# A change to a kernel

A Trainium2 kernel in raw Bass. Each change is traced through the code before it is run; then its result is given, and at the end why.

## The inputs

From the reference program:

~~~python
D_MODEL = 1024
BATCH = 1
SEQ = 512
DEPTH = 2
GRID_W = 64
CTX_LEN = 256
HEAD_DIM = 64
MIX_HALF = D_MODEL // 2
N_MOD = 9
D_FF = ((8 * D_MODEL // 3 + 127) // 128) * 128
EPS = 1e-6
ROPE_THETA = 10000.0
NEG = -1e30
N_EVEN = (DEPTH + 1) // 2
N_ODD = DEPTH // 2
A_HEADS = MIX_HALF // HEAD_DIM
A_KV_HEADS = A_HEADS // 4
WINDOW = 128
A_BLOCK = 128
A_W = A_HEADS * HEAD_DIM
A_KV = A_KV_HEADS * HEAD_DIM
B_GROUPS = MIX_HALF // HEAD_DIM
B_CHUNK = 128
B_W = B_GROUPS * HEAD_DIM
EVEN_SPLIT = [A_W, A_W + A_KV, A_W + 2 * A_KV, A_W + 2 * A_KV + B_W]
EVEN_IN = A_W + 2 * A_KV + 2 * B_W
EVEN_MIX = A_W + B_W
POOL_WINDOWS = (2, 4, 8, 16)
C_GROUPS = len(POOL_WINDOWS)
C_W = MIX_HALF
C_GROUP_W = C_W // C_GROUPS
D_HEADS = MIX_HALF // HEAD_DIM
D_W = D_HEADS * HEAD_DIM
NA_ROWS = 8
NA_COLS = 16
ODD_SPLIT = [C_W, C_W + D_W, C_W + 2 * D_W]
ODD_IN = C_W + 3 * D_W
ODD_MIX = C_W + D_W
DEPTH_2 = 1
HEAD_DIM_2 = 128
DN_HEADS = D_MODEL // 256
CONV_WIDTH = 4
CHUNK = 64
def setup_inputs(seed=0):
    out = dict(first_inputs(seed))
    for name, value in second_inputs(seed + 1).items():
        if name != "x":
            out[name + "_2"] = value
    return out
def setup_inputs(seed=0):
    import zlib
    import numpy as np
    out = dict(_drawn_inputs(seed))
    spreads = {}
    factors = {'ctx': 2.836,
     'a_q_gain': 8.0,
     'a_k_gain': 8.0,
     'a_sink': 8.0,
     'b_v_gain': 7.67,
     'b_bias': 3.44,
     'c_scale': 2.851,
     'd_q_gain': 8.0,
     'd_k_gain': 8.0,
     'd_rpb': 8.0,
     'norm_w_2': 5.685,
     'dn_dt_bias_2': 8.0,
     'dn_norm_w_2': 8.0,
     'q_norm_w_2': 8.0,
     'k_norm_w_2': 8.0}
    for name, (base, spread) in spreads.items():
        noise = np.random.default_rng([zlib.crc32(name.encode()), seed]).standard_normal(out[name].shape)
        drawn = base * np.exp(spread * noise) if base else spread * noise
        out[name] = jnp.asarray(drawn.astype(out[name].dtype))
    for name, factor in factors.items():
        out[name] = (out[name] * factor).astype(out[name].dtype)
    return out
~~~

## The kernel

This version passes the check below. Parts that the changes do not touch are left out, as marked.

~~~python
import concourse.bass as bass
from concourse import mybir
import math
import numpy as np
from contextlib import ExitStack
P = 128
D = 1024
KD = D // P
TX, TC = 512, 256
T = TX + TC
TZ = T + 2
ZROW = T + 64
# ... lines 13 to 34 left out
class Stage:
    def __init__(self, name, tiles, chunks, mode):
        self.name, self.tiles, self.chunks, self.mode = name, tiles, chunks, mode
        self.segs = SEGS[mode]
        self.parts = PARTS_OF["x" if mode == "own_x" else "full" if mode == "full+" else mode]
        self.tokens = T if mode.startswith("full") else TX
        self.biased = mode.endswith("+")
        self.origin = 512 - HALF if mode.startswith("full") else 0
        self.n, self.pitch, self.alone = [], 1024, False
class Tile:
    def __init__(self, n, stage, k):
        self.n, self.stage, self.k = n, stage, k
        self.words = {"ada": 2 * 512, "mod": D}.get(stage.name, stage.chunks * P)
        self.slot, self.free, self.p = None, None, None
def plan():
    stages = []
    for f in range(4):
        for i, (_, pairs) in enumerate(PARTS):
            stages += [Stage(f"ffn{f}_up{i}", 2 * pairs, KD, "full+" if f < 3 else "x"),
                       Stage(f"ffn{f}_down{i}", KD, pairs, "full" if f < 3 else "own_x")]
        if f == 0:
            stages += [Stage("ev_qkv", 7, KD, "full+"), Stage("ev_uv", 8, KD, "full+"),
                       Stage("ev_out", 8, KD, "full")]
            stages[-2].alone = True
# ... lines 59 to 66 stand in the diff
               Stage("br_swa", 8, 4, "own_x"), Stage("out", 8, KD, "x")]
    for s in second:
        s.pitch = 512
    return stages + second
def stream(stages):
    ada, mods = Stage("ada", ADA_START, 2, "own_x"), Stage("mod", sum(MODS.values()), KD, "own_x")
    tiles, left = [], 0
    def add(stage):
        tile = Tile(len(tiles), stage, len(stage.n))
        stage.n.append(tile.n)
        tiles.append(tile)
    for _ in range(ADA_START):
        add(ada)
    for s in stages:
        if s.name.endswith("up0"):
            left = MODS.get(s.name[:4], 0)
        for k in range(s.tiles):
            if left and not (s.name.endswith("up0") and k < 4):
                add(mods)
                left -= 1
            add(s)
    for p, tile in enumerate(x for x in tiles if x.stage is not mods):
# ... lines 89 to 91 left out
def build(nc, t):
# ... lines 93 to 95 left out
    ST = {s.name: s for s in STAGES}
# ... lines 97 to 100 left out
    with ctx:
# ... lines 102 to 106 left out
        def sb(name, at, shape, dt=f32):
# ... lines 108 to 146 left out
        nmx = small("nmx", [4])
        rsum = small("rsum", [4])
# ... lines 149 to 153 left out
        psum = ctx.enter_context(nc.psum_tensor("psum", [P, 4096], f32))
# ... lines 155 to 210 left out
        for i, n_ in enumerate(names):
# ... lines 212 to 226 left out
        for i, n_ in enumerate(names):
# ... lines 228 to 258 left out
        w_hi, w_lo, tile_done, drained = S("w_hi"), S("w_lo"), S("tile_done"), S("drained")
        silu_done, gate_scaled = S("silu_done"), S("gate_scaled")
        DR, SILU, last_in, slot = {}, {}, {}, 1
        for tile in PROD:
            slot = 0 if tile.stage.alone else 1 - slot
# ... lines 264 to 268 left out
            if slot in last_in:
                last = last_in[slot]
                if last.n in DR:
                    tile.free = (drained, DR[last.n])
# ... lines 273 to 292 left out
        def all_drained(stage):
            return DR[stage.n[-1]]
        def acc(n, a, b):
            at = TILES[n].slot * TILES[n].stage.pitch + TILES[n].stage.origin
# ... lines 297 to 324 left out
        def split_hi(act, n):
# ... lines 326 to 331 left out
        def split_lo(dve, n):
# ... lines 333 to 341 left out
        def chunk_products(stage, n, q, xh, xl):
            at = TILES[n].slot * stage.pitch
            for j, (w, x) in enumerate(((wh, xh), (wh, xl), (wl, xh))):
# ... lines 345 to 354 left out
        def products(pe, stage, xh, xl, ready=None, side=None, then=None, own_ready=None, freed=None, first=0):
            if ready:
                first = 2
                pair = stage.n[0:2]
                for q in range(stage.chunks):
                    ready(q)
                    for n in pair:
# ... lines 362 to 380 left out
        def act_tiles(act, stage, use=None):
            for k, n in enumerate(stage.n):
                for m in MODS_BEFORE[n]:
                    split_hi(act, m + AHEAD)
                split_hi(act, n + AHEAD)
                if use:
                    use(n, k)
        def dve_tiles(dve, stage, use):
            for k, n in enumerate(stage.n):
                for m in MODS_BEFORE[n]:
                    split_lo(dve, m + AHEAD)
                split_lo(dve, n + AHEAD)
                use(n, k)
        def drain_row(dve, stage, n, dst, lead=0):
# ... lines 395 to 404 left out
            ins.then_inc(drained, 1)
# ... lines 406 to 413 left out
        def residual(dve, stage, gate, n, k):
# ... lines 415 to 422 left out
            last.then_inc(drained, 1)
# ... lines 424 to 486 left out
        def next_operand(act, k, stage):
            def use(n, c):
                act.wait_ge(drained, DR[n])
# ... lines 490 to 492 left out
        def squares_of(act, k, stage):
            def use(n, c):
                act.wait_ge(drained, DR[n])
# ... lines 496 to 515 left out
        def norm_roots(act, k):
            act.wait_ge(n_sum, k + 1)
            at = norm_first(k)
            nc.scalar.activation(rf[:, at:T], psum[:, NPS + at:NPS + T], ACT.Sqrt,
                                 bias=eps_c[:, 0:1], scale=1.0 / D).then_inc(n_sd, 1)
# ... lines 521 to 545 left out
        def norm_act(act, k, tokens, scale, bias):
            act.wait_ge(n_sum, k + 1)
            nc.scalar.activation(ncol[:, 0:tokens // P], psum[:, NSUM:NSUM + tokens // P], ACT.Sqrt,
                                 bias=eps_c[:, 0:1], scale=1.0 / D).then_inc(n_sd, 1)
            act.wait_ge(mod_done, MOD_OF_NORM[k])
            for c in range(KD):
                act.wait_ge(n_t, c + 1)
                nc.scalar.activation(scr[:, c % 2, 0:tokens], scr[:, c % 2, 0:tokens], ACT.Identity,
                                     bias=bias(c, 0), scale=scale(c, 0)).then_inc(n_zf, 1)
# ... lines 555 to 580 left out
        def ffn_parts(f):
            return [(ST[f"ffn{f}_up{i}"], ST[f"ffn{f}_down{i}"], f * NJ + at) for i, (at, _) in enumerate(PARTS)]
        def ffn_pe(pe, f):
# ... lines 584 to 586 left out
            for up, down, pairs in ffn_parts(f):
                if pairs > f * NJ:
                    products(pe, up, zh, zl)
                elif f < 3:
# ... lines 591 to 594 left out
        def ffn_act(act, f):
# ... lines 596 to 598 left out
            for up, down, pairs in ffn_parts(f):
                def silu(n, j):
# ... lines 601 to 608 left out
                    else:
                        act.wait_ge(gate_scaled, pairs + j // 2 + 1)
                        for g, _, _, a in up.parts:
                            part = to[:, a:a + (TX, TC)[g]]
                            last = nc.scalar.activation(part, part, ACT.Silu,
                                                        bias=gshift[:, j // 2 % 2, g:g + 1])
# ... lines 615 to 617 left out
        def ffn_dve(dve, f):
# ... lines 619 to 622 left out
            for up, down, pairs in ffn_parts(f):
                def hidden(n, j):
# ... lines 625 to 648 left out
                    ins.then_inc(drained, 1)
                    dve.wait_ge(drained, DR[n])
# ... lines 651 to 681 left out
        def c_rows_pool(pool, times):
            if times:
                pool.wait_ge(tile_done, done(EO.n[0]))
                pool.wait_ge(drained, DR[EO.n[0]])
# ... lines 686 to 691 left out
        def mod_rows(dve, n):
# ... lines 693 to 701 left out
            for g in range(both):
                last = nc.vector.scalar_tensor_tensor(w if g == both - 1 else psum[:, MOD_AT:MOD_AT + D], w, 1.0,
                                                      cb[:, g, :], ALU.mult, ALU.mult,
                                                      accum_out=mod[:, layer, kind, c + i, g:g + 1])
# ... lines 706 to 711 left out
        def mod_finish(dve, layer, kind, c, both, ins):
# ... lines 713 to 718 left out
            elif kind in (2, 8):
# ... lines 720 to 803 left out
        def start_act(act):
# ... lines 805 to 808 left out
            for a in (0, 2, 4):
# ... lines 810 to 812 left out
                nc.scalar.activation(xsq[:, 0, :], xin[:, a, :], ACT.Square, accum_out=ssx[:, a:a + 1]).then_inc(x_sq, 1)
# ... lines 814 to 830 left out
            split_hi(act, ADA_START)
            operand_hi(act, 0, 3)
            split_hi(act, ADA_START + 1)
# ... lines 834 to 838 left out
        def start_dve(dve):
# ... lines 840 to 843 left out
            for a in (1, 3, 5):
# ... lines 845 to 847 left out
                nc.vector.scalar_tensor_tensor(xsq[:, 1, :], xin[:, a, :], 1.0, xin[:, a, :], ALU.mult, ALU.mult,
                                               accum_out=ssx[:, a:a + 1]).then_inc(x_sq, 1)
# ... lines 850 to 864 left out
            split_lo(dve, ADA_START)
            operand_lo(dve, 0, 3, scale)
            split_lo(dve, ADA_START + 1)
# ... lines 868 to 927 left out
        def head_roots(act, gr):
            act.wait_ge(hn_mm, gr.items[-1].k + 1)
            nc.scalar.activation(gr.rr[:, 0, 0:gr.total], psum[:, gr.sums:gr.sums + gr.total], ACT.Sqrt,
                                 bias=eps_c[:, 0:1], scale=gr.mean).then_inc(hn_sd, 1)
# ... lines 932 to 961 left out
        at_qk, at_s, at_e, at_p, at_t, at_pc, at_pv, at_o = [S("att_" + x) for x in
            ("scores", "scores_read", "exp", "probs", "transposed", "probs_t", "pv", "out")]
        O0, PT0 = 3072, 2048
        class Unit:
# ... lines 966 to 969 left out
            def probs(self, c, w):
                return self.s[:, self.i % 2, c:c + w]
# ... lines 972 to 977 left out
        def add_units(name, us):
            for i, u in enumerate(us):
# ... lines 980 to 982 left out
        def att_pe(pe, name, fill):
            us = units[name]
            for i in range(len(us) + 2):
                if i < len(us):
                    u = us[i]
                    if i >= 1:
                        pe.wait_ge(at_s, u.u)
# ... lines 990 to 992 left out
                if 1 <= i < len(us) + 1:
# ... lines 994 to 997 left out
                    for j in range(len(u.vals)):
                        last = nc.tensor.transpose(psum[:, PT0 + j * P:PT0 + (j + 1) * P],
                                                   u.probs(j * P, P), ident[:])
                    last.then_inc(at_t, 1)
                if i > 1:
                    u = us[i - 2]
                    pe.wait_ge(at_pc, u.u + 1)
                    if u.i >= 1:
                        pe.wait_ge(at_o, u.u)
                    for j, v in enumerate(u.vals):
# ... lines 1008 to 1011 left out
        def att_act(act, name, fill):
            us = units[name]
            for i in range(len(us) + 2):
# ... lines 1015 to 1021 left out
                if i < len(us):
                    u = us[i]
                    w, k = len(u.vals) * P, u.u % 4
                    act.wait_ge(at_s, u.u + 1)
                    nc.scalar.activation(u.probs(0, w), u.probs(0, w), ACT.Exp, bias=nmx[:, k:k + 1],
                                         accum_out=rsum[:, k:k + 1]).then_inc(at_e, 1)
                fill(ATT_FILLS[i])
        def att_dve(dve, name, fill):
            us = units[name]
            def scale_scores(u):
                w, k = len(u.vals) * P, u.u % 4
                dve.wait_ge(at_qk, u.u + 1)
                if u.i > 1:
                    dve.wait_ge(at_t, u.u - 1)
                for c, cw, m, scale in u.segs:
                    ins = nc.vector.scalar_tensor_tensor(u.probs(c, cw), u.scores(c, cw), scale, m,
                                                         ALU.mult, ALU.add)
                link(dve, "dve", ins)
                link(dve, "dve", nc.vector.reduce_max(nmx[:, k:k + 1], u.probs(0, w), AX.X))
                nc.vector.tensor_scalar(nmx[:, k:k + 1], nmx[:, k:k + 1], -1.0, None, ALU.mult).then_inc(at_s, 1)
            def divide(u):
                w, k = len(u.vals) * P, u.u % 4
                dve.wait_ge(at_e, u.u + 1)
                link(dve, "dve", nc.vector.reciprocal(rinv[:, k:k + 1], rsum[:, k:k + 1]))
                nc.vector.tensor_scalar(u.probs(0, w), u.probs(0, w), rinv[:, k:k + 1], None,
                                        ALU.mult).then_inc(at_p, 1)
            for i in range(len(us) + 2):
                if i < len(us):
                    scale_scores(us[i])
                fill(ATT_FILLS[i])
                if i < len(us):
                    divide(us[i])
                if i > 1:
                    u = us[i - 2]
                    dve.wait_ge(at_pv, u.u + 1)
                    nc.vector.tensor_copy(u.out, u.output()).then_inc(at_o, 1)
# ... lines 1058 to 1070 left out
        class Along:
            def __init__(self, *stages):
                self.units = [(s, k, q) for s in stages for k in range(s.tiles) for q in range(s.chunks)]
# ... lines 1074 to 1085 left out
        def even_pool(pool):
# ... lines 1087 to 1095 left out
            for i, u in enumerate(EUNITS):
# ... lines 1097 to 1100 left out
        class EvenUnit:
            def __init__(self, u, hd, n):
# ... lines 1103 to 1116 left out
                elif n in (1, 2):
                    self.masks = (self.scores(512, 3 * P).rearrange("p (a k) -> p a k", a=3)[:, 0:3:2, :],
                                  ev_mask[:].rearrange("p (a k) -> p a k", a=2))
                elif n < 4:
# ... lines 1121 to 1128 left out
            def probs(self):
                return ev_s[:, self.u % 2, 0:self.w]
# ... lines 1131 to 1165 left out
        def qk_square(act, i):
            row = KROW + i if i < 2 else QROW + i - 2
            act.wait_ge(drained, DR[EQ.n[row]])
# ... lines 1169 to 1171 left out
        def qk_root(act, i):
            act.wait_ge(e_sum, i + 1)
            if i < 2:
                nc.scalar.activation(er[:, 6 * i:6 * i + 6], psum[:, E_SUM + 6 * i:E_SUM + 6 * i + 6], ACT.Sqrt,
                                     bias=eps_c[:, 0:1], scale=1.0 / 64).then_inc(e_root, 1)
            else:
                c = 12 * i - 12
                nc.scalar.activation(er[:, c:c + 12], psum[:, E_SUM + c:E_SUM + c + 12], ACT.Sqrt,
                                     bias=eps_c[:, 2:3], scale=1.0).then_inc(e_root, 1)
# ... lines 1181 to 1202 left out
        def rotate(pe, j):
# ... lines 1204 to 1206 left out
            else:
                pe.wait_ge(drained, DR[EQ.n[row]])
# ... lines 1209 to 1238 left out
        def beside_act(act, run, i, count):
            row = lambda k: ev[:, VVROW + k, :]
            if i in DRAIN:
                k = DRAIN[i]
                act.wait_ge(drained, DR[EU.n[k]])
# ... lines 1244 to 1252 left out
            for s, k, q in run.take(count, True):
                if q == 0:
                    split_hi(act, s.n[k] + AHEAD)
# ... lines 1256 to 1264 left out
            if i == VV_ROOT:
                act.wait_ge(v_sum, 4)
                nc.scalar.activation(vr[:], psum[:, E_SUM + 64:E_SUM + 112], ACT.Sqrt,
                                     bias=eps_c[:, 0:1], scale=1.0 / 64).then_inc(e_root, 1)
        def beside_dve(dve, run, i, count):
# ... lines 1270 to 1282 left out
            for s, k, q in run.take(count, True):
                if q == 0:
                    split_lo(dve, s.n[k] + AHEAD)
# ... lines 1286 to 1328 left out
        def cat_hi(act, j):
# ... lines 1330 to 1332 left out
            else:
                act.wait_ge(at_o, 12 * (c - 4) + 12)
# ... lines 1335 to 1344 left out
        def even_pe(pe):
# ... lines 1346 to 1380 left out
            pe.wait_ge(drained, all_drained(EQ))
            pe.wait_ge(ev_mask_in, 16)
            def score(i):
                u = EUNITS[i]
                pe.wait_ge(zq_in, i + 2)
                if i == SECOND_S:
                    pe.wait_ge(drained, all_drained(EU))
                elif i:
                    pe.wait_ge(at_e, i if i < SECOND_S else i - 1)
# ... lines 1390 to 1396 left out
            def transposes(i):
# ... lines 1398 to 1401 left out
                for j in range(len(u.vals)):
                    last = nc.tensor.transpose(psum[:, E_PT + j * P:E_PT + (j + 1) * P],
                                               u.probs()[:, j * P:(j + 1) * P], ident[:])
                last.then_inc(at_t, 1)
            def values(i):
                u = EUNITS[i]
                pe.wait_ge(at_pc, i + 1)
                if i >= 1:
                    pe.wait_ge(at_o, i)
                for j, v in enumerate(u.vals):
# ... lines 1412 to 1437 left out
        def even_act(act):
# ... lines 1439 to 1451 left out
            for i in range(NE + 2):
                if i < NE:
                    u = EUNITS[i]
                    act.wait_ge(at_s, i + 1)
                    nc.scalar.activation(u.probs(), u.scores(u.c0, u.w), ACT.Exp, bias=nmx[:, u.k:u.k + 1],
                                         scale=er[:, u.factor:u.factor + 1],
                                         accum_out=rsum[:, u.k:u.k + 1]).then_inc(at_e, 1)
                    nc.scalar.activation(esink[:, u.k:u.k + 1], cols[:, SINK + u.hd:SINK + u.hd + 1], ACT.Exp,
                                         bias=nmx[:, u.k:u.k + 1]).then_inc(at_sink, 1)
# ... lines 1461 to 1466 left out
                if i >= 2:
                    u = EUNITS[i - 2]
                    act.wait_ge(at_pv, i - 1)
                    nc.scalar.activation(u.out, psum[u.r, E_OUT:E_OUT + P], ACT.Copy).then_inc(at_o, 1)
# ... lines 1471 to 1474 left out
            def squares_before(n, k):
                if k:
                    act.wait_ge(drained, DR[EO.n[k - 1]])
# ... lines 1478 to 1481 left out
            for c in range(KD):
                if c < KD - 1:
                    act.wait_ge(z_free, c + 1)
                else:
                    act.wait_ge(drained, DR[EO.n[c]])
                operand_hi(act, 2, c)
            square(act, 2, KD - 1, T)
        def even_dve(dve):
# ... lines 1490 to 1517 left out
            def divide(i):
                u = EUNITS[i]
                r = slice(u.k, u.k + 1)
                dve.wait_ge(at_sink, i + 1)
                link(dve, "dve", nc.vector.tensor_tensor(rsum[:, r], rsum[:, r], esink[:, r], ALU.add))
                link(dve, "dve", nc.vector.reciprocal(rinv[:, r], rsum[:, r]))
                nc.vector.tensor_scalar(u.probs(), u.probs(), rinv[:, r], None, ALU.mult).then_inc(at_p, 1)
            def maximum(i):
                u = EUNITS[i]
                m = nmx[:, u.k:u.k + 1]
# ... lines 1528 to 1531 left out
                nc.vector.tensor_scalar(m, m, er[:, 48 + u.factor:49 + u.factor], nsinks[:, u.hd:u.hd + 1],
                                        ALU.mult, ALU.min).then_inc(at_s, 1)
            dve.wait_ge(ev_mask_in, 16)
            for i in range(NE + 2):
                if SECOND_S <= i < NE:
                    maximum(i)
                if 1 <= i <= NE:
                    divide(i - 1)
# ... lines 1540 to 1546 left out
                if i - 1 in CAT_STEPS:
                    cat_lo(dve, CAT_STEPS[i - 1])
            cat_lo(dve, 7)
            dve.wait_ge(mod_done, 12)
            def out_tile(n, k):
                if k == KD - 1:
                    for c in range(4):
                        operand_lo(dve, 2, c, norm_scale(2))
                residual(dve, EO, lambda c, g: mod[:, 0, 5, c, g:g + 1], n, k)
                if k >= 2:
                    add_squares(dve, 2, k - 2, T)
            dve_tiles(dve, EO, out_tile)
            for c in range(4, KD):
                operand_lo(dve, 2, c, norm_scale(2))
            for c in (KD - 2, KD - 1):
                add_squares(dve, 2, c, T)
        OX, OKV0, OKV, OO = ST["od_in_x"], ST["od_in_kv0"], ST["od_in_kv"], ST["od_out"]
        od_loaded = S("od_loaded")
        nb_in = [S("nb_loaded0"), S("nb_loaded1")]
        q_padded = S("odd_query_padded")
# ... lines 1567 to 1574 stand in the diff
        def columns_first(ap):
# ... lines 1576 to 1584 stand in the diff
                if self.n < 3:
                    at, self.bias = self.n * P, nbias[:, self.hd % 2, 0:512]
                    self.keys = [(k[:, at:at + 256], 0, 256), (k[:, TX:T], 256, 256)]
                    tiles = (self.n, self.n + 1, 4, 5)
                else:
                    self.bias = nbias[:, self.hd % 2, 256:768]
                    self.keys = [(k[:, TX:T], 0, 256), (k[:, 0:P], 256, P), (k[:, 3 * P:TX], 256 + P, P)]
                    tiles = (4, 5, 0, 3)
                self.vals = [ovt[:, a, self.m * P:(self.m + 1) * P] for a in tiles]
                self.query = query_tile(ox[:, self.m if self.hd % 2 else 4 + self.m, :], self.n)
                if self.n < 3:
                    self.out = [(0, 64 + self.n * P, P)]
                else:
# ... lines 1598 to 1624 stand in the diff
        def roots(k):
            return 2 * k + 1
        def factors(k):
            return 2 * k + 2
        def turned(m, part):
            return 4 * m + 2 * part + 1
        def copied(m, part):
            return 4 * m + 2 * part + 2
        def kv_done(m, v):
            return DR[OKV0.n[v]] if m == 0 else DR[OKV.n[2 * m - 2 + v]]
        def odd_pool(pool):
            pool.wait_ge(tile_done, done(OX.n[0] - 1))
            pool.dma_start(wpool[:], t["wpool"]).then_inc(od_loaded, 16)
            pool.dma_start(pcnt[:], t["c_pcnt"]).then_inc(od_loaded, 16)
            for hd in range(2):
                pool.dma_start(nbias[:, hd % 2, :], t["nbias"][hd]).then_inc(nb_in[hd % 2], 16)
            pool.wait_ge(pool_mm, 4)
            for m in range(4):
                nc.gpsimd.memset(ox[0:64, m, :], 0.0)
# ... lines 1644 to 1647 left out
            for hd in range(2, 8):
                pool.wait_ge(at_s, OU0 + 4 * (hd - 1))
                pool.dma_start(nbias[:, hd % 2, :], t["nbias"][hd]).then_inc(nb_in[hd % 2], 16)
        def pool_sum(pe, g):
# ... lines 1652 to 1655 left out
            nc.tensor.matmul(psum[:, POOL_AT[g]:POOL_AT[g] + TX], wpool[:, g, :], ox[:, g, :],
                             start=True, stop=True).then_inc(pool_mm, 1)
        def pool_copy(act, g):
            act.wait_ge(pool_mm, g + 1)
            nc.scalar.activation(h[:, 2 * g:2 * g + 2, TX:T], psum[:, POOL_AT[g]:POOL_AT[g] + TX]
                                 .rearrange("p (a n) -> p a n", a=2), ACT.Copy,
                                 scale=cols[:, CS + g:CS + g + 1]).then_inc(pool_cp, 1)
        def q_square(act, m):
            act.wait_ge(drained, DR[OX.n[4 + m]])
# ... lines 1665 to 1667 left out
        def q_sum(pe, m):
            pe.wait_ge(o_sq, m + 1)
            for n in range(4):
                c = O_AUX + 8 * m + 2 * n
# ... lines 1672 to 1674 left out
        def k_square(act, m):
            act.wait_ge(drained, kv_done(m, 0))
# ... lines 1677 to 1680 left out
        def k_sum(pe, m):
# ... lines 1682 to 1686 left out
            for a in range(6):
                c = O_AUX + 2 * a
# ... lines 1689 to 1693 left out
        def od_root(act, k):
# ... lines 1695 to 1698 left out
            nc.scalar.activation(f, psum[:, O_AUX:O_AUX + f.shape[-1]], ACT.Sqrt,
                                 bias=eps_c[:, 0:1], scale=1.0 / 64).then_inc(o_factors, 1)
# ... lines 1701 to 1709 left out
        def odd_spread(pe, m, part):
# ... lines 1711 to 1714 left out
            for a in range(first, end):
                c = O_AUX + (a - first) * P
# ... lines 1717 to 1719 left out
        def odd_k_norm(dve, m, part):
# ... lines 1721 to 1723 left out
            nc.vector.scalar_tensor_tensor(k, k, cols[:, DK:DK + 1], psum[:, O_AUX:O_AUX + (end - first) * P],
                                           ALU.mult, ALU.mult).then_inc(o_kn, 1)
        def v_turn(pe, m, part):
            if part:
                pe.wait_ge(o_vals, copied(m, 0))
            else:
                pe.wait_ge(drained, kv_done(m, 1))
                pe.wait_ge(o_kn, 2 * m + 2)
            first, end = SPANS[part]
            for a in range(first, end):
                c = O_AUX + (a - first) * P
                last = nc.tensor.transpose(psum[:, c:c + P], okv[:, 4 + m, a * P:(a + 1) * P], ident[:])
            last.then_inc(o_vals, 1)
        def v_copy(act, m, part):
            act.wait_ge(o_vals, turned(m, part))
            first, end = SPANS[part]
            nc.scalar.activation(ovt[:, first:end, m * P:(m + 1) * P], psum[:, O_AUX:O_AUX + (end - first) * P]
# ... lines 1741 to 1753 left out
        def odd_cat_hi(act, c):
            if c == 0:
                act.wait_ge(tile_done, done(OKV.n[-1]))
            if c < 4:
                act.wait_ge(pool_cp, c + 1)
            else:
                act.wait_ge(at_o, OU0 + 8 * (c - 4) + 8)
# ... lines 1761 to 1766 left out
        def odd_pe(pe):
            def border(k):
                if k >= 6:
                    pool_sum(pe, k - 6)
                    q_sum(pe, k - 6)
            products(pe, OX, zh, zl, **beside_first(pe, 4), then=border)
            def later(k):
                if k == 0:
                    pool_sum(pe, 2)
                    pool_sum(pe, 3)
                q_sum(pe, 2 + k)
            products(pe, OKV0, zh, zl, then=later)
            run = Along(OKV)
            for turn, count in enumerate(OD_BEFORE):
                if turn == 1:
                    k_sum(pe, 0)
                if turn in (2, 3):
                    odd_spread(pe, 0, turn - 2)
                if turn == 4:
                    v_turn(pe, 0, 0)
# ... lines 1787 to 1800 stand in the diff
            def transposes(i):
                u = OUNITS[i]
                pe.wait_ge(at_p, u.u + 1)
                if i:
                    pe.wait_ge(at_pc, u.u)
                for j in range(4):
                    last = nc.tensor.transpose(psum[:, O_PT + j * P:O_PT + (j + 1) * P],
                                               u.probs()[:, j * P:(j + 1) * P], ident[:])
                last.then_inc(at_t, 1)
            def values(i):
                u = OUNITS[i]
# ... lines 1812 to 1819 stand in the diff
                last.then_inc(at_pv, 1)
            for i in range(NO + 3):
                if i < NO:
                    score(i)
                along_pe(pe, run, od_chunks(i))
                if 2 <= i < NO + 2:
                    transposes(i - 2)
                if i >= 3:
                    values(i - 3)
                if i in K_SUM:
                    k_sum(pe, K_SUM[i])
                if i in K_SPREAD:
                    odd_spread(pe, K_SPREAD[i], 0)
                if i in K_LATER:
                    odd_spread(pe, K_LATER[i], 1)
                if i in V_TURN:
                    v_turn(pe, V_TURN[i], 0)
# ... lines 1837 to 1844 stand in the diff
        def odd_act(act):
            def along(n, k):
                if k == 0:
                    norm_roots(act, 4)
                if k >= 6:
                    q_square(act, k - 6)
            act_tiles(act, OX, along)
            def later(n, k):
                for g in ((0, 1), (2, 3))[k]:
                    pool_copy(act, g)
                q_square(act, 2 + k)
            act_tiles(act, OKV0, later)
            run = Along(OKV)
            for turn, count in enumerate(OD_BEFORE):
                if turn == 0:
                    k_square(act, 0)
                    od_root(act, 0)
                if turn == 1:
                    od_root(act, 1)
                    k_repeat(act, 0)
                if turn == 4:
                    v_copy(act, 0, 0)
# ... lines 1867 to 1883 stand in the diff
                    for c, to, w in u.out:
                        ins = nc.scalar.activation(ox[u.r, 4 + u.m, to:to + w], u.sums()[u.r, c:c + w], ACT.Copy)
                    ins.then_inc(at_o, 1)
                if i in K_SQUARE:
                    k_square(act, K_SQUARE[i])
                if i in K_SUM:
                    od_root(act, K_SUM[i] + 1)
                if i in K_FACTOR:
                    k_repeat(act, K_FACTOR[i])
                if i in V_TURN:
# ... lines 1894 to 1900 stand in the diff
            act_tiles(act, OO, squares_of(act, 5, OO))
        def beside_splits(eng, run, count, split):
            for s, k, q in run.take(count):
                if q == 0:
                    split(eng, s.n[k] + AHEAD)
        def odd_dve(dve):
            link(dve, "dve", nc.vector.tensor_scalar(cols[:, DK:DK + 1], cols[:, DK:DK + 1], cols[:, DQ:DQ + 1], 0.125,
                                                     ALU.mult, ALU.mult))
            def drain_columns(stage, n, dst, turned=0):
                dve.wait_ge(tile_done, done(n))
                for g, s, e, a in stage.parts:
                    x, to, f = acc(n, a, a + e - s), dst[:, s:e], rf[:, TC:T] if g == 0 else rf[:, 0:TC]
                    if g:
                        ins = nc.vector.tensor_tensor(to, x, f, ALU.mult)
                        continue
                    x, to, f = rows_first(x), columns_first(to), rows_first(f)
                    for first, end in ((turned, GW), (0, turned))[:1 + (turned > 0)]:
                        at = (first - turned) % GW
                        ins = nc.vector.tensor_tensor(to[:, :, at:at + end - first], x[:, :, first:end],
# ... lines 1920 to 1924 left out
                ins.then_inc(drained, 1)
            def pool_group(g):
                if g == 0:
                    dve.wait_ge(drained, DR[OX.n[3]])
# ... lines 1929 to 1953 left out
            dve_tiles(dve, OKV0, lambda n, k: drain_columns(OKV0, n, okv[:, 4 * k]))
            def drain_kv(k):
                drain_columns(OKV, OKV.n[k], okv[:, k % 2 * 4 + k // 2 + 1])
            run = Along(OKV)
            for turn, count in enumerate(OD_BEFORE):
                if turn in (0, 1):
                    od_reciprocal(dve, turn)
                if turn in (2, 3):
                    odd_k_norm(dve, 0, turn - 2)
                beside_splits(dve, run, count, split_lo)
            def scale_scores(u):
                m = nmx[:, u.k:u.k + 1]
                dve.wait_ge(at_qk, u.u + 1)
                if u.i > 2:
                    dve.wait_ge(at_t, u.u - 2)
                if u.n == 0:
                    dve.wait_ge(nb_in[u.hd % 2], 16 * (u.hd // 2 + 1))
                link(dve, "dve", nc.vector.scalar_tensor_tensor(u.probs(), u.scores(), u.scale, u.bias,
                                                                ALU.mult, ALU.add))
                link(dve, "dve", nc.vector.reduce_max(m, u.probs(), AX.X))
                nc.vector.tensor_scalar(m, m, -1.0, None, ALU.mult).then_inc(at_s, 1)
            def divide(u):
                r = slice(u.k, u.k + 1)
                dve.wait_ge(at_e, u.u + 1)
# ... lines 1978 to 1996 stand in the diff
            dve.wait_ge(mod_done, 30)
            drain_residual(dve, OO, lambda c, g: mod[:, 1, 5, c, g:g + 1], 5)
        DI, DZ, GD = ST["dn_in"], ST["dn_z"], ST["gates_dn"]
        SW = [ST[f"swa{hd}_in"] for hd in range(4)]
        BD, SZ, GS, BS, OU = ST["br_dn"], ST["swa_z"], ST["gates_swa"], ST["br_swa"], ST["out"]
        dn_loaded, conv_d, conv_s, ba_mm, ba_w, z_silu, gates_d, dn_fin, dn_hi, dn_lo = [S(x) for x in
            ("dn_loaded", "conv_done", "conv_silu", "ba_sum", "ba_split", "z_silu", "decay_done",
             "dn_gated", "dn_hi", "dn_lo")]
        s_zero, dmask_loaded, x_out, x_back = [S(x) for x in
            ("state_zero", "dn_masks_loaded", "x_put_away", "x_taken_back")]
        g_sig, sz_silu = S("gates_sig"), S("swz_silu")
        BA0, BAR = 1024, 1536
        ba_rows, ba_cp = S("ba_rows"), S("ba_rows_copied")
        ALOG, DTB = 35, 39
        BETA, SPX, SPM, SPE, GG, EAL, NAB = 0, 1, 2, 3, 4, 5, 6
        SM = 7
        def along_pe(pe, run, count, then=None):
            for s, k, q in run.take(count):
                n = s.n[k]
# ... lines 2016 to 2023 left out
        def along_act(act, run, count, use):
# ... lines 2025 to 2027 left out
            for s, k, q in run.take(count):
                if q == 0:
                    split_hi(act, s.n[k] + AHEAD)
                if q == s.chunks - 1:
                    run.late.append((s, k))
        def along_dve(dve, run, count, drain):
# ... lines 2034 to 2036 left out
            for s, k, q in run.take(count):
                if q == 0:
                    split_lo(dve, s.n[k] + AHEAD)
# ... lines 2040 to 2063 left out
        def bank(b, n=512):
# ... lines 2065 to 2068 left out
        def dn_pool(pool):
            pool.wait_ge(drained, all_drained(ST["ffn3_down2"]))
# ... lines 2071 to 2081 left out
        def dn_cols_pe(pe, pair):
            w = waiter(pe)
            for a in pair:
# ... lines 2085 to 2114 left out
        def dn_invert_pe(pe, pair):
            w = waiter(pe)
            for a in pair:
# ... lines 2118 to 2123 left out
            for lv in LV:
                for a in pair:
# ... lines 2126 to 2135 left out
                for a in pair:
# ... lines 2137 to 2148 left out
            for a in pair:
# ... lines 2150 to 2158 left out
        def dn_state_pe(pe, pair, fill):
            w = waiter(pe)
            def new_values(a, half):
                if a + half == 0:
                    pe.wait_ge(s_zero, 1)
                elif half:
                    w(dd, "s0", a)
                elif a % 2:
# ... lines 2167 to 2169 left out
                elif a % 2 == 0:
# ... lines 2171 to 2193 left out
            a0, a1 = pair
# ... lines 2195 to 2212 left out
        def dn_pair_act(act, pair, fill):
# ... lines 2214 to 2216 left out
            w(dp, "col", pair[1])
            for a in pair:
                run(dncol[:, SM + 3 * (a % 2), 0:8], bank(GCOL, 16)[:, a % 2 * 8:a % 2 * 8 + 8])
            for a in pair:
                buf, sm = dnbs[a % 2], SM + 3 * (a % 2)
                w(dd, "dl", a)
                nc.scalar.activation(dncol[:, sm + 1, 0:4], dncol[:, sm, 0:4], ACT.Exp)
                run(dncol[:, sm + 1, 4:8], dncol[:, sm, 8:12], ACT.Exp)
# ... lines 2225 to 2227 left out
                run(buf["wt"][:], bank4(ROW), ACT.Exp)
                w(dd, "et", a)
                run(buf["et"][:], buf["et"][:], ACT.Exp)
            fill(HEADS)
            for a in pair:
                w(dp, "ut", a)
                run(dnbs[a % 2]["tt"][:], bank4(ROW + a % 2))
            for lv in LV:
                for a in pair:
                    w(dp, f"x{lv}", a)
                    run(dnbs[a % 2]["xx"][:], bank4(XB[a % 2]))
            for a in pair:
# ... lines 2240 to 2242 left out
            for a in pair:
# ... lines 2244 to 2247 left out
        def dn_pair_dve(dve, pair, fill):
# ... lines 2249 to 2254 left out
            for a in pair:
# ... lines 2256 to 2258 left out
            for a in pair:
# ... lines 2260 to 2290 left out
            for lv in LV:
                if lv < 5:
                    for a in pair:
# ... lines 2294 to 2296 left out
                for a in pair:
# ... lines 2298 to 2304 left out
            for a in pair:
# ... lines 2306 to 2318 left out
        def dn_pe(pe):
# ... lines 2320 to 2331 left out
            for c in range(KD):
                for j, (x, w) in enumerate(((zh, wbah), (zh, wbal), (zl, wbah))):
# ... lines 2334 to 2346 left out
            for pair in PAIRS:
                dn_cols_pe(pe, pair)
                for a in pair:
                    dn_head_pe(pe, a)
                fill(HEADS)
                dn_invert_pe(pe, pair)
                dn_state_pe(pe, pair, fill)
# ... lines 2354 to 2357 left out
        def dn_act(act):
# ... lines 2359 to 2381 left out
            act.wait_ge(drained, all_drained(DZ))
# ... lines 2383 to 2390 left out
            link(act, "act", nc.scalar.activation(dncol[:, SPE, :], dncol[:, SPM, :], ACT.Exp))
            nc.scalar.activation(dncol[:, EAL, 0:4], cols[:, ALOG:ALOG + 4], ACT.Exp)
            nc.scalar.activation(dncol[:, SPE, :], dncol[:, SPE, :], ACT.Ln, bias=eps_c[:, 1:2]).then_inc(sp_s, 1)
            fill(GATES0)
            act.wait_ge(x_out, 16)
            for pair in PAIRS:
                dn_pair_act(act, pair, fill)
# ... lines 2398 to 2408 left out
        def drain_gate(dve):
            def use(s, k):
                n = s.n[k]
                dve.wait_ge(tile_done, done(n))
                nc.vector.tensor_tensor(gate_room(k), halves(acc(n, 0, TX)), halves(rf[:, TC:T]),
                                        ALU.mult).then_inc(drained, 1)
            return use
        def dn_dve(dve):
            dve.wait_ge(tile_done, done(DI.n[0] - 1))
            link(dve, "dve", nc.vector.memset(dn[:, :, 0:4], 0.0))
            def conv(n, m):
                if m == 0:
                    dve.wait_ge(dn_loaded, 32)
                dve.wait_ge(drained, DR[n])
# ... lines 2423 to 2468 left out
            for pair in PAIRS:
                dn_pair_dve(dve, pair, fill)
# ... lines 2471 to 2506 left out
        def swa_pool(pool):
# ... lines 2508 to 2510 left out
            pool.wait_ge(at_o, NU_ODD + 16)
# ... lines 2512 to 2521 left out
        def sw_square(act, hd, m):
            i = 6 * hd + m
            act.wait_ge(drained, DR[SW[hd].n[m]])
# ... lines 2525 to 2527 left out
        def sw_drain(dve, hd, n, m):
            dve.wait_ge(tile_done, done(n))
            nc.vector.tensor_tensor(blocks(sx[hd % 2][:, m, :]), order(acc(n, 0, TX)), order(rf[:, TC:T]),
                                    ALU.mult).then_inc(drained, 1)
# ... lines 2532 to 2556 left out
        def swa_pe(pe):
# ... lines 2558 to 2561 left out
            for hd in range(4):
# ... lines 2563 to 2566 left out
                pe.wait_ge(drained, all_drained(SW[hd]))
                pe.wait_ge(at_o, NU_ODD + 4 * hd)
# ... lines 2569 to 2599 left out
        def swa_act(act):
# ... lines 2601 to 2603 left out
            def along_first(n, k):
                if k == 0:
                    act.wait_ge(drained, all_drained(GD))
# ... lines 2607 to 2610 left out
            for hd in range(4):
# ... lines 2612 to 2615 left out
                nc.scalar.activation(swr[:, hd % 2, 0:12], psum[:, SW_SUMS:SW_SUMS + 12], ACT.Sqrt,
                                     bias=eps_c[:, 3:4], scale=1.0)
                nc.scalar.activation(swr[:, hd % 2, 12:24], psum[:, SW_SUMS + 12:SW_SUMS + 24], ACT.Sqrt,
                                     bias=eps_c[:, 0:1], scale=1.0 / P).then_inc(sw_root, 1)
# ... lines 2620 to 2629 left out
        def swa_dve(dve):
# ... lines 2631 to 2634 left out
            def drain(s, k):
                n = s.n[k]
                if s is BD:
                    dve.wait_ge(g_sig, 2)
                    dve.wait_ge(tile_done, done(n))
                    nc.vector.tensor_tensor(gate_room(k), halves(acc(n, 0, TX)), gate_room(k),
                                            ALU.mult).then_inc(drained, 1)
                elif s is SZ:
                    dve.wait_ge(tile_done, done(n))
                    nc.vector.tensor_tensor(szt[:, k, :], acc(n, 0, TX), rf[:, TC:T], ALU.mult).then_inc(drained, 1)
# ... lines 2645 to 2647 left out
            for hd in range(4):
# ... lines 2649 to 2656 left out
                dve.wait_ge(drained, all_drained(SW[hd]))
# ... lines 2658 to 2678 left out
        def tail_pe(pe):
# ... lines 2680 to 2682 left out
            def transpose_chunk(c):
                pe.wait_ge(drained, DR[OU.n[c]])
# ... lines 2685 to 2697 left out
        def tail_act(act):
            act.wait_ge(drained, all_drained(SZ))
            nc.scalar.activation(szt[:], szt[:], ACT.Silu).then_inc(sz_silu, 1)
            def sigmoid_of(n, k):
# ... lines 2702 to 2704 left out
                act.wait_ge(drained, DR[n])
# ... lines 2706 to 2719 left out
        def tail_dve(dve):
            def gates(n, k):
                if k == 0:
                    dve.wait_ge(sz_silu, 1)
                    dve.wait_ge(at_o, NU_ODD + 16)
# ... lines 2725 to 2729 left out
                nc.vector.tensor_tensor(gs[:, k, :], acc(n, 0, TX), rf[:, TC:T], ALU.mult).then_inc(drained, 1)
            dve_tiles(dve, GS, gates)
            def gate_swa(n, k):
                dve.wait_ge(tile_done, done(n))
                dve.wait_ge(gs_sig, k + 1)
                nc.vector.tensor_tensor(gs[:, k, :], acc(n, 0, TX), gs[:, k, :], ALU.mult).then_inc(drained, 1)
                dve.wait_ge(drained, DR[n])
# ... lines 2737 to 2822 left out
def shape_constants():
# ... lines 2824 to 2859 left out
    j, at = i // 32, i % 32 * 16 + i // 32 * 4
# ... lines 2861 to 2865 left out
    for g, w in enumerate((2, 4, 8, 16)):
# ... lines 2867 to 2879 left out
def lay_out(inp):
# ... lines 2881 to 2895 left out
    for i, (at, pairs) in enumerate(PARTS):
# ... lines 2897 to 2950 left out
~~~

## The check

Each version is built for the chip and then run in the instruction-level simulator with its race detector on. The run must end, and the outputs must be finite and agree with the reference within bounds. A version can fail by a data race, a semaphore race, a deadlock, NaN or inf, wrong values, a read of memory that it has not written, or a refusal by the build. The simulator fills memory that was never written with NaN and refuses most reads of bytes that still belong to an earlier tile.

## Change 1, to the kernel above

~~~diff
--- before.py
+++ after.py
@@ -59,8 +59,6 @@
         if f == 2:
             stages += [Stage("od_in_x", 8, KD, "x+"), Stage("od_in_kv0", 2, KD, "full+"),
                        Stage("od_in_kv", 6, KD, "full+"), Stage("od_out", 8, KD, "x")]
-            stages[-2].alone = True
-            stages[-1].pitch = 512
     second = [Stage("dn_in", 12, KD, "x"), Stage("dn_z", 4, KD, "x"), Stage("gates_dn", 8, KD, "x")]
     second += [Stage(f"swa{h}_in", 9, KD, "x") for h in range(4)]
     second += [Stage("br_dn", 8, 4, "own_x"), Stage("swa_z", 4, KD, "x"), Stage("gates_swa", 8, KD, "x"),
@@ -1567,8 +1565,8 @@
         pool_in, pool_mm, pool_cp = S("pooled"), S("pool_sum"), S("pool_copied")
         o_sq, o_sum, o_factors, o_rep, o_spr, o_kn, o_vals, o_cat_hi, o_cat_lo = [S("odd_" + x) for x in
             ("sq", "sum", "factors", "repeated", "spread", "k_normed", "values_turned", "cat_hi", "cat_lo")]
-        O_S, O_PT, O_AUX, O_OUT = 1024, 2048, 2560, 3072
-        POOL_AT = (2048, 3072, 3584, 2048)
+        O_S, O_PT, O_AUX, O_OUT = (2048, 512), 2560, 3072, (3584, 1536)
+        POOL_AT = (2048, 2560, 3584, 2048)
         GW, GH = 64, 8
         def rows_first(ap):
             return ap.rearrange("p (r c) -> p r c", c=GW)
@@ -1576,9 +1574,13 @@
             return ap.rearrange("p (c r) -> p r c", r=GH)
         def query_tile(ap, n):
             return ap[:, n * P:(n + 1) * P]
+        OD_BEFORE = (2, 1, 1, 1, 1)
+        OD_CHUNKS = [2, 2, 2, 2, 2, 2, 1, 1] * 3
         class OddUnit:
             def __init__(self, i):
                 self.i, self.u, self.hd, self.n = i, total["u"] + i, i // 4, i % 4
+                self.pair = i >= len(OD_CHUNKS)
+                self.second = i > len(OD_CHUNKS)
                 self.m, self.k = self.hd // 2, self.u % 4
                 self.r = slice(self.hd % 2 * 64, self.hd % 2 * 64 + 64)
                 k = okv[:, self.m, :]
@@ -1598,27 +1600,26 @@
                     self.out = [(0, 448, 64), (64, 0, 64)]
                 self.scale = orr[:, 8 * self.m + 2 * self.n + self.hd % 2:8 * self.m + 2 * self.n + self.hd % 2 + 1]
             def scores(self):
-                return psum[:, O_S + self.i % 2 * 512:O_S + self.i % 2 * 512 + 512]
+                at = O_S[self.pair and self.i % 2]
+                return psum[:, at:at + 512]
             def probs(self):
                 return od_s[:, self.i % 3, :]
             def sums(self):
-                return psum[:, O_OUT + self.i % 2 * 512:O_OUT + self.i % 2 * 512 + P]
+                at = O_OUT[self.pair and self.i % 2]
+                return psum[:, at:at + P]
         OUNITS = [OddUnit(i) for i in range(32)]
         NO = len(OUNITS)
         OU0 = total["u"]
         total["u"] += NO
         NU_ODD = total["u"]
-        OD_BEFORE = (2, 1, 1, 1, 1)
-        OD_CHUNKS = [2, 2, 2, 2, 2, 2, 1, 1] * 3
         assert sum(OD_BEFORE) + sum(OD_CHUNKS) == OKV.tiles * KD
         OD_END = [next(i for i in range(24) if sum(OD_BEFORE) + sum(OD_CHUNKS[:i + 1]) >= KD * (k + 1))
                   for k in range(OKV.tiles)]
         def od_chunks(i):
             return OD_CHUNKS[i] if i < len(OD_CHUNKS) else 0
         OD_DRAIN = {e + 1: k for k, e in enumerate(OD_END)}
-        K_SUM, K_FACTOR, K_SPREAD, K_LATER = [{e + a: k // 2 + 1 for k, e in enumerate(OD_END) if k % 2 == 0}
-                                              for a in (2, 3, 4, 5)]
-        K_SQUARE = {e + 1: k // 2 + 1 for k, e in enumerate(OD_END) if k % 2 == 0}
+        K_SQUARE, K_SUM, K_FACTOR, K_SPREAD, K_LATER = [
+            {e + a: k // 2 + 1 for k, e in enumerate(OD_END) if k % 2 == 0} for a in (2, 2, 3, 4, 5)]
         V_TURN, V_LATER = [{e + a: k // 2 + 1 for k, e in enumerate(OD_END) if k % 2} for a in (2, 3)]
         OD_CAT = {25: (0, 1), 26: (2, 3), 27: (4,), 28: (5,), 29: (6,)}
         OD_OUT = {27: 0, 28: 1, 29: 2, 30: 3, 31: 4, 32: 5, 33: 6}
@@ -1787,14 +1788,15 @@
                 chunks_pe(pe, run, count)
             v_turn(pe, 0, 1)
             pe.wait_ge(pool_cp, 4)
-            pe.wait_ge(drained, all_drained(OKV0))
             def score(i):
                 u = OUNITS[i]
                 if i % 4 == 0:
                     pe.wait_ge(q_padded, 2 * u.m + 2)
                     pe.wait_ge(o_kn, 2 * u.m + 2)
-                if i >= 2:
-                    pe.wait_ge(at_s, u.u - 1)
+                if i == len(OD_CHUNKS) + 1:
+                    pe.wait_ge(drained, all_drained(OKV))
+                if i:
+                    pe.wait_ge(at_s, u.u - u.second)
                 for k, c, w in u.keys:
                     last = nc.tensor.matmul(u.scores()[:, c:c + w], u.query, k, start=True, stop=True)
                 last.then_inc(at_qk, 1)
@@ -1812,8 +1814,8 @@
                 pe.wait_ge(at_pc, u.u + 1)
                 if i % 8 == 0:
                     pe.wait_ge(o_vals, copied(u.m, 1))
-                if i >= 2:
-                    pe.wait_ge(at_o, u.u - 1)
+                if i:
+                    pe.wait_ge(at_o, u.u - u.second)
                 for j, v in enumerate(u.vals):
                     last = nc.tensor.matmul(u.sums(), v, od_pt[:, i % 2, j * P:(j + 1) * P],
                                             start=j == 0, stop=j == 3)
@@ -1837,8 +1839,6 @@
                 if i in V_LATER:
                     v_turn(pe, V_LATER[i], 1)
                 if i in OD_OUT:
-                    if OD_OUT[i] == 0:
-                        pe.wait_ge(drained, all_drained(OKV))
                     out_chunk(pe, OD_OUT[i])
             out_chunk(pe, KD - 1)
             products(pe, OO, zh, zl, first=2)
@@ -1867,17 +1867,18 @@
                 beside_splits(act, run, count, split_hi)
             v_copy(act, 0, 1)
             for i in range(NO + 3):
+                if i < NO:
+                    u = OUNITS[i]
+                    act.wait_ge(at_s, u.u + 1)
+                    nc.scalar.activation(u.probs(), u.probs(), ACT.Exp, bias=nmx[:, u.k:u.k + 1],
+                                         accum_out=rsum[:, u.k:u.k + 1]).then_inc(at_e, 1)
+                beside_splits(act, run, od_chunks(i), split_hi)
                 if 2 <= i < NO + 2:
                     u = OUNITS[i - 2]
                     act.wait_ge(at_t, u.u + 1)
                     if i >= 4:
                         act.wait_ge(at_pv, u.u - 1)
                     nc.scalar.activation(od_pt[:, i % 2, :], psum[:, O_PT:O_PT + 512], ACT.Copy).then_inc(at_pc, 1)
-                if i < NO:
-                    u = OUNITS[i]
-                    act.wait_ge(at_s, u.u + 1)
-                    nc.scalar.activation(u.probs(), u.probs(), ACT.Exp, bias=nmx[:, u.k:u.k + 1],
-                                         accum_out=rsum[:, u.k:u.k + 1]).then_inc(at_e, 1)
                 if i >= 3:
                     u = OUNITS[i - 3]
                     act.wait_ge(at_pv, u.u + 1)
@@ -1894,7 +1895,6 @@
                     v_copy(act, V_TURN[i], 0)
                 if i in V_LATER:
                     v_copy(act, V_LATER[i], 1)
-                beside_splits(act, run, od_chunks(i), split_hi)
                 for c in OD_CAT.get(i, ()):
                     odd_cat_hi(act, c)
             odd_cat_hi(act, KD - 1)
@@ -1978,19 +1978,19 @@
                 link(dve, "dve", nc.vector.reciprocal(rinv[:, r], rsum[:, r]))
                 nc.vector.tensor_scalar(u.probs(), u.probs(), rinv[:, r], None, ALU.mult).then_inc(at_p, 1)
             for i in range(NO + 3):
+                if i < NO:
+                    scale_scores(OUNITS[i])
+                if 1 <= i <= NO:
+                    divide(OUNITS[i - 1])
                 if i in OD_DRAIN:
                     drain_kv(OD_DRAIN[i])
                 if i in K_FACTOR:
                     od_reciprocal(dve, K_FACTOR[i] + 1)
-                if i < NO:
-                    scale_scores(OUNITS[i])
-                beside_splits(dve, run, od_chunks(i), split_lo)
-                if 1 <= i <= NO:
-                    divide(OUNITS[i - 1])
                 if i in K_SPREAD:
                     odd_k_norm(dve, K_SPREAD[i], 0)
                 if i in K_LATER:
                     odd_k_norm(dve, K_LATER[i], 1)
+                beside_splits(dve, run, od_chunks(i), split_lo)
                 for c in OD_CAT.get(i - 1, ()):
                     odd_cat_lo(dve, c)
             odd_cat_lo(dve, KD - 1)
~~~

### Trace

1. Hunks in order.
- `plan`: `od_in_kv` loses `alone`; `od_out` goes from pitch 512 back to 1024. Touches tile slots in PSUM.
- Constants: scores move to columns 2048 and 512, `O_PT` to 2560, `O_AUX` to 3072, outputs to 3584 and 1536; pool group 1 moves from 3072 to 2560.
- `OddUnit`: new `pair`, `second`; `scores()` and `sums()` index with `pair`. `OD_CHUNKS` moves up.
- `K_SQUARE` moves from e+1 to e+2.
- PE: the `OKV0` drain wait goes, `OKV` drain wait moves to `score(25)`; `at_s` and `at_o` thresholds change.
- ACT: exp and splits go ahead of the `od_pt` copy.
- DVE: scale and divide go ahead of drains; splits go last.

2. Slots and banks. A bank is 512 fp32 columns. OKV is a full stage of 768 tokens with pitch 1024, so slot 0 lies in columns 0 to 1023 (banks 0, 1) and slot 1 in 1024 to 2047 (banks 2, 3). Scores at 2048 are bank 4, `O_PT` bank 5, `O_AUX` bank 6, first output bank 7. None meets an OKV accumulator. `od_out` is mode "x": origin 0, 512 tokens, so banks 0 and 2. The second score buffer is bank 1 and the second output is bank 3. All are disjoint from OO, so a `start=True` there clears no OO bits; the Trainium skill says the clear covers the whole 2 KiB bank, which is why this separation matters.

3. New names. `OD_CHUNKS` has 24 entries and stands before the class. `O_S[self.pair and self.i % 2]` gives index False, that is 0, for i < 24; i=24 gives 0, i=25 gives 1. `second` is true from 25. `O_AUX` and `O_PT` are still scalars wherever printed.

4. Trips. `OD_BEFORE` sums to 6, then 42 more gives 48 = 6·8, so the assertion holds. Running sums 8, 10, 12, 14, 16 ... give `OD_END` = 0, 4, 9, 13, 18, 23. Drains are at 1, 5, 10, 14, 19, 24. `K_SQUARE` and `K_SUM` are at 2, 11, 20; `K_FACTOR` 3, 12, 21; `K_SPREAD` 4, 13, 22; `K_LATER` 5, 14, 23; `V_TURN` 6, 15, 25; `V_LATER` 7, 16, 26.

5. Is the score buffer overwritten before its reader? For i=1 to 24, `at_s >= u.u` means all earlier units have been scaled, including i=24 after 23. The increment follows the linked scale, so the PSUM read is over. For i=25 the wait is OU0+24 and bank 1 is new. For i=26 it is OU0+25, so unit 24 has left bank 4. For i=31 it is OU0+30: unit 29 has left bank 1. Closed.

6. Does bank 1 or 3 still hold OKV data? `if i == len(OD_CHUNKS) + 1` waits for `all_drained(OKV)` before the first use of bank 1 at score 25. Values 25, first in bank 3, come at PE trip 28, later on the same queue. Closed, provided the wait can be met: DVE drains tile 5 at trip 24 after `scale_scores(24)` and `divide(23)`, which need score 24 and exp 23; tile 5's products end at PE trip 23. No cycle.

7. Outputs. Values i waits `at_o >= u.u` up to 24, so bank 7 is free after the ACT copy of i-1. Values 26 wait OU0+25, so unit 24 is copied. In the loop, values(i-3) need the copy of unit i-4, made at ACT trip i-1. Closed.

8. The removed `OKV0` wait. It guarded banks 2 and 3, where scores used to be. Bank 4 was last the pool's, guarded by `pool_cp >= 4`. The keys still come through `o_kn`, and the values through `kv_done(m, 1)` in `v_turn`. Closed.

9. Pool and auxiliary banks. Pool 1 in bank 5 and pool 2 in bank 7 are copied before `transposes(0)` and `values(0)` by the same `pool_cp >= 4`. Moving pool 1 out of 3072 is needed, as `q_sum(0)` writes bank 6 at border 6 while pool 1 would sit there. The norm's sums at `NPS` have a left-out address; ACT's `norm_roots(act, 4)` is issued in OX tile 0, and `q_sum` waits on squares of drained tile 4, which needs `rf` from those roots. Pool 3 still reuses pool 0's 2048; its guard is in left-out, unchanged lines.

10. OKV accumulator reuse. Tile 2 starts at chunk 16, trip 5, in tile 0's slot, drained at trip 1; tile 3 at trip 10 needs tile 1 (trip 5); tile 4 at 14 needs tile 2 (10); tile 5 at 19 needs tile 3 (14). `tile.free` carries these counts; the lines that wait on it are left out, but the former single slot needed them at every tile. OO tiles 0 and 1 follow the trip-25 wait.

11. Can the new ACT order deadlock? At trip i, exp(i) needs scale(i), which needs score(i) and transposes(i-3) (`at_t >= u.u - 2`), at PE trip i-1. Those need divide(i-3), at DVE trip i-2, and the `od_pt` copy of i-4, at ACT trip i-2. Nothing points back to ACT trip i. Then the copy of i-2 needs PE trip i's transposes, which need divide(i-2) at DVE trip i-1 and copy i-3 at ACT trip i-1. Closed.

12. Splits. Tiles begin at trips 1, 5, 10, 14, 19, each exactly after a trip that ended the previous tile. A split placed earlier in ACT's trip therefore depends on products of an earlier trip at most, if its buffer wait is the previous tile's; the split body is left out. DVE's splits come after k_norm; at trip 5 k_norm waits for PE's spread, behind tile 2's chunks, whose low halves were prepared `AHEAD` tiles before. No cycle is shown.

13. Does `K_SQUARE` at the same trip as `K_SUM` invert anything? ACT's text runs `k_square` before `od_root`. At trip 11, PE does values(8), then `k_sum(2)`; ACT copies output 8, then squares, then takes the root. The square's drain was DVE trip 10. DVE's reciprocal at 12, ACT's repeat at 12, PE's spread at 13 and DVE's norm at 13 follow in order. `score(8)`, `score(16)`, `score(24)` find `o_kn` from trips 5, 14, 23. Closed.

14. SBUF reuse. `od_s[i % 3]` is rewritten only after transposes of i-3. `od_pt` for unit j waits `at_pv >= u.u - 1`, so values j-2 are over. `nmx` and `rsum` have four places, and divide runs one unit behind scale. For i=NO, `divide(31)` still runs. Closed.

15. Later stages. Six OKV tiles alternate, an even number, and OO keeps pitch 1024 like ffn3's x stages, so banks 0 and 2 continue under `tile.free`. Bank 1 and 3 users finish before the last cat chunk, which waits for `at_o` at OU0+32. Closed.

16. Weighing. No printed line gives a race, a cycle or a wrong operand. The riskiest new access is score 25 into bank 1, the former OKV accumulator, closed by `pe.wait_ge(drained, all_drained(OKV))`. What remains is the unseen split and auxiliary guards. The forecast is that the version will pass.

Verdict before the run: it passes the check (chance of passing: 86 in 100).

### Result

The version passed the check. It also gave the right result on a Trainium2 chip.

## Why change 1 passed

A near version failed with a data race:

~~~text
PsumBankConflict: PSUM bank conflict (core 0): PE WRITE(psum) and the earlier Activation READ(psum) both use PSUM bank 7, partitions 0-31, and nothing orders them: the earlier instruction is Activation instruction #790 and engine PE is only synchronized with Activation instructions through #789.
Prior Instruction I-3187 : ACT Activation wait:S[att_pv]>=49 out=[dt.float32@ox_105_set+2112:[[4096, 64], [1, 128]]] in=[dt.float32@psum_set+3584:[[4096, 64], [1, 128]], 0, 1, 0] func=ActivationFunctionType.Copy  update:S[att_out]++1
[cut]
~~~

From that version to this one:

~~~diff
--- before.py
+++ after.py
@@ -1566,5 +1566,5 @@
         o_sq, o_sum, o_factors, o_rep, o_spr, o_kn, o_vals, o_cat_hi, o_cat_lo = [S("odd_" + x) for x in
             ("sq", "sum", "factors", "repeated", "spread", "k_normed", "values_turned", "cat_hi", "cat_lo")]
-        O_S, O_PT, O_AUX, O_OUT = (2048, 512), 2560, 3072, 3584
+        O_S, O_PT, O_AUX, O_OUT = (2048, 512), 2560, 3072, (3584, 1536)
         POOL_AT = (2048, 2560, 3584, 2048)
         GW, GH = 64, 8
@@ -1581,4 +1581,5 @@
                 self.i, self.u, self.hd, self.n = i, total["u"] + i, i // 4, i % 4
                 self.pair = i >= len(OD_CHUNKS)
+                self.second = i > len(OD_CHUNKS)
                 self.m, self.k = self.hd // 2, self.u % 4
                 self.r = slice(self.hd % 2 * 64, self.hd % 2 * 64 + 64)
@@ -1605,5 +1606,6 @@
                 return od_s[:, self.i % 3, :]
             def sums(self):
-                return psum[:, O_OUT + self.i % 4 * P:O_OUT + self.i % 4 * P + P]
+                at = O_OUT[self.pair and self.i % 2]
+                return psum[:, at:at + P]
         OUNITS = [OddUnit(i) for i in range(32)]
         NO = len(OUNITS)
@@ -1792,10 +1794,8 @@
                     pe.wait_ge(q_padded, 2 * u.m + 2)
                     pe.wait_ge(o_kn, 2 * u.m + 2)
-                if u.pair:
-                    if i == len(OD_CHUNKS):
-                        pe.wait_ge(drained, all_drained(OKV))
-                    pe.wait_ge(at_s, u.u - 1)
-                elif i:
-                    pe.wait_ge(at_s, u.u)
+                if i == len(OD_CHUNKS) + 1:
+                    pe.wait_ge(drained, all_drained(OKV))
+                if i:
+                    pe.wait_ge(at_s, u.u - u.second)
                 for k, c, w in u.keys:
                     last = nc.tensor.matmul(u.scores()[:, c:c + w], u.query, k, start=True, stop=True)
@@ -1815,6 +1815,6 @@
                 if i % 8 == 0:
                     pe.wait_ge(o_vals, copied(u.m, 1))
-                if i >= 4:
-                    pe.wait_ge(at_o, u.u - 3)
+                if i:
+                    pe.wait_ge(at_o, u.u - u.second)
                 for j, v in enumerate(u.vals):
                     last = nc.tensor.matmul(u.sums(), v, od_pt[:, i % 2, j * P:(j + 1) * P],
~~~

It could most easily break where a value product lands in a PSUM bank that ACT is still emptying. `sums()` now uses one bank, column 3584 (bank 7), for units 0 to 24, then alternates it with column 1536 (bank 3). `pe.wait_ge(at_o, u.u - u.second)` matches that: through unit 24 the previous unit must be copied out. From 25, only units up to two back must be.

The near version put four 128-column outputs in bank 7, with no `at_o` wait for the first four units and then `u.u - 3`. That protects columns, not the bank. Its message names ACT's copy from psum+3584, waiting `att_pv`>=49 (unit `u.u` 48, `i % 4` equal to 0), against a PE write in bank 7, with PE synchronized only through #789. The write is likely the next unit's value matmul, 128 columns on; the message does not print that instruction.

The deciding rule is in the message and in the Trainium skill's PSUM page: two engines must be ordered per bank and quadrant, even at disjoint columns. Before the change, alternate banks with `at_o` at `u.u - 1` gave that order.

The trace in hindsight. The forecast was right. Step 7 decided it: it matches each `at_o` threshold to the bank's previous reader, the protection the near version lacked. Step 5 does the same for scores.

Step 9 is false in "`q_sum(0)` writes bank 6 at border 6 while pool 1 would sit there". Border 6 runs `pool_sum(pe, 0)` and `q_sum(pe, 0)`; `pool_sum(pe, 1)` comes at border 7, so `q_sum(1)` is the first auxiliary write after it.

Step 16 ranks the bank 1 entry as riskiest; the near run failed in bank 7 instead.

Steps 9, 10 and 12 rest partly on left-out lines: `NPS`, the waits on `tile.free`, and the split bodies. The pass settles those doubts for the check, and the chip run gave the right result.

To carry over. When PSUM outputs are moved so that several units share a bank, check each TensorE write's wait against the last ScalarE read anywhere in that bank and quadrant, not only of the same columns.
